# A change to a kernel

A Trainium2 kernel in Tile for eight cores. Each change is traced through the code before it is run; then its result is given, and at the end why.

## The inputs

From the reference program:

~~~python
D_MODEL = 1024
BATCH = 1
SEQ = 1024
DEPTH = 1
N_META = 16
D_MIX = D_MODEL
D_LRU = D_MIX // 2
D_CC = D_MIX - D_LRU
LRU_HEADS = 8
LRU_HEAD_DIM = D_LRU // LRU_HEADS
CC_GROUPS = 8
LRU_CONV_W = 4
CC_CONV_W = 31
LRU_C = 8.0
D_FF = 4 * D_MODEL
EPS = 1e-6
kernel_name = "hymba_style_rglru_conformer_conv_hybrid"
_first_inputs = setup_float32
_narrow_inputs = setup_float32
~~~

The reference program's inputs, by name, type and shape, before any split over the cores:

~~~text
x: bfloat16 [1, 1024, 1024]
meta_tokens: bfloat16 [16, 1024]
norm_mix_g: bfloat16 [1, 1024]
w_in: bfloat16 [1, 1024, 2048]
lru_conv_w: bfloat16 [1, 4, 512]
lru_conv_b: bfloat16 [1, 512]
lru_gate_a_w: bfloat16 [1, 8, 64, 64]
lru_gate_a_b: bfloat16 [1, 512]
lru_gate_x_w: bfloat16 [1, 8, 64, 64]
lru_gate_x_b: bfloat16 [1, 512]
lru_a_param: bfloat16 [1, 512]
cc_conv_w: bfloat16 [1, 31, 512]
cc_conv_b: bfloat16 [1, 512]
cc_ln_g: bfloat16 [1, 512]
cc_ln_b: bfloat16 [1, 512]
out_norm_lru_g: bfloat16 [1, 512]
out_norm_cc_g: bfloat16 [1, 512]
w_out: bfloat16 [1, 1024, 1024]
norm_mlp_g: bfloat16 [1, 1024]
w_mlp_up: bfloat16 [1, 1024, 4096]
w_mlp_down: bfloat16 [1, 4096, 1024]
norm_final_g: bfloat16 [1024]
~~~

## The kernel

This version passes the check below. Lines that stand in the diff are not repeated here, as marked.

~~~python
import numpy as np
# ... lines 2 to 11 stand in the diff
NT = 128
W = H + NT
# ... lines 14 to 27 stand in the diff
        tab[r, :, 0] = 1.0 if r == 0 else 0.0
# ... lines 29 to 118 stand in the diff
        nc.vector.tensor_scalar(sp2[:], apc, -1.0, 0.0, ALU.mult, ALU.max)
# ... lines 120 to 189 stand in the diff
        q = sb.tile([128, 4, NS], F32, name="q")
        nc.scalar.activation(q[:], tr[:], ACT.Sqrt)
        av = sb.tile([128, 4, NS], F32, name="av")
# ... lines 193 to 198 stand in the diff
        hl = sb.tile([128, 4, NS], F32, name="hl")
        ca = sb.tile([128, 4, NT], F32, name="ca")
# ... lines 201 to 343 stand in the diff
~~~

## The check

Each version is built for the chip and then run in the instruction-level simulator with its race detector on. The run must end, and the outputs must be finite and agree with the reference within bounds. A version can fail by a data race, a semaphore race, a deadlock, NaN or inf, wrong values, a read of memory that it has not written, or a refusal by the build. The simulator fills memory that was never written with NaN and refuses most reads of bytes that still belong to an earlier tile. Tile gives a tile its slot at its first write; tiles of one tag take their slots in the order in which the code first writes them, while other ready work may be reordered; a deadlock over slots is found when the kernel is built. The race detector takes semaphore waits and drains, with what follows from them, as order. Queue order serves between TensorE's matmuls and transposes, except in the row-tile case below; on another engine it does not order a compute instruction's write after an earlier compute instruction's read, whatever the distance. It also counts as data races, when nothing orders them, two engines on one PSUM bank and 32-partition quadrant, reads included; two matmuls from different row tiles of one tiling mode into one bank and quadrant; and two Pool instructions in which different Q7 cores both read or both write the same 16 partitions, the cores being counted from each operand's start partition. A wait on an engine's compute instruction covers its earlier compute instructions. Most reads of SBUF or PSUM bytes last written under another tensor's name are refused, padding included.

## Change 1, to the kernel above

~~~diff
--- before.py
+++ after.py
@@ -2,10 +2,12 @@
 import concourse.bass as bass
 import concourse.tile as tile
 from concourse import mybir
+from concourse.libnrt import CoreAddress, get_dma_mask_from_physical, logical_to_physical_core_id
 F32 = mybir.dt.float32
 BF16 = mybir.dt.bfloat16
 ALU = mybir.AluOpType
 ACT = mybir.ActivationFunctionType
+ENG = mybir.EngineType
 GROUP = [list(range(8))]
 EPS = 1e-6
 H = 32
@@ -14,14 +16,15 @@
 LO = 16
 NS = W - LO
 def input_shard_spec():
-    return {}
+    return {"w_mlp_up": (None, None, "hbm"), "w_mlp_down": (None, "hbm", None)}
+def peer(arm, rank):
+    me = logical_to_physical_core_id(arm.logical, arm.node_id_4)
+    to = logical_to_physical_core_id(arm.logical - arm.logical % 8 + rank, arm.node_id_4)
+    a = CoreAddress.from_physical(to)
+    return a.pnc, a.rid, get_dma_mask_from_physical(me, to)
 def kernel(tc, ins, outs):
     nc = tc.nc
     out = outs[0]
-    w_in = ins["w_in"][0]
-    w_out = ins["w_out"][0]
-    w_up = ins["w_mlp_up"][0]
-    w_dn = ins["w_mlp_down"][0]
     x = ins["x"][0]
     tab = np.zeros((8, 128, 16), np.float32)
     for r in range(8):
@@ -29,90 +32,157 @@
         tab[r, :, 1] = 0.0 if r == 0 else 1.0
         if r:
             tab[r, :, 2 + r - 1] = 1.0
+        tab[r, 0:32, 10] = 0.0 if r == 0 else 1.0
+        tab[r, 48:64, 10] = 1.0 if r == 0 else 0.0
     tab_d = nc.inline_tensor(tab, name="core_tab")
-    eye_d = nc.inline_tensor(np.eye(128, dtype=np.float32), name="eye_tab")
-    pid = nc.sync.partition_id()
-    with tc.sbuf_pool(name="sb", bufs=1) as sb, tc.psum_pool(name="ps", bufs=1) as ps:
+    with tc.sbuf_pool(name="sb", bufs=1) as sb, tc.psum_pool(name="ps", bufs=1) as ps, \
+            tc.manual_schedule(engines={ENG.PE, ENG.Activation, ENG.DVE, ENG.Pool, ENG.SP}):
         xo = sb.tile([128, 1024], BF16, name="xo")
-        xh = sb.tile([H, 1024], BF16, name="xh")
-        xm = sb.tile([H, 1024], BF16, name="xm")
+        xhm = sb.tile([64, 1024], BF16, name="xhm")
         ctab = sb.tile([128, 16], F32, name="ctab")
+        wi = sb.tile([128, 8, 2048], BF16, name="wi", tag="wi")
+        rowa = sb.tile([24, 128], BF16, name="rowa")
+        rowb = sb.tile([24, 128], BF16, name="rowb")
+        cw = sb.tile([31, 512], BF16, name="cw")
+        lw = sb.tile([4, 512], BF16, name="lw")
+        cbr = sb.tile([1, 512], BF16, name="cbr")
+        gw = sb.tile([128, 2, 4, 64], BF16, name="gw")
+        wo = sb.tile([128, 8, 1024], BF16, name="wo")
+        up = sb.tile([128, 8, 2048], BF16, name="up")
+        dn = sb.tile([128, 16, 1024], BF16, name="dn")
+        wi_d = ins["w_in"][0].rearrange("(k p) c -> p k c", p=128)
+        up_d = ins["w_mlp_up"][0].rearrange("(k p) c -> p k c", p=128)
+        dn_d = ins["w_mlp_down"][0].rearrange("(k p) c -> p k c", p=128)
+        va = [("norm_mix_g", 8), ("lru_conv_b", 4), ("lru_gate_a_b", 4), ("lru_gate_x_b", 4), ("lru_a_param", 4)]
+        vb = [("cc_ln_g", 4), ("cc_ln_b", 4), ("out_norm_lru_g", 4), ("out_norm_cc_g", 4), ("norm_mlp_g", 8)]
+        place = {}
+        for t, vs in ((rowa, va), (rowb, vb)):
+            o = 0
+            for n, c in vs:
+                place[n] = (t, o, c)
+                o += c
+        def vec_load(eng, n):
+            t, o, c = place[n]
+            eng.dma_start(out=t[o:o + c, :], in_=ins[n][0].rearrange("(a p) -> a p", p=128))
+        def wi_load(eng, g, k0, k1):
+            eng.dma_start(out=wi[:, k0:k1, g * 512:(g + 1) * 512], in_=wi_d[:, k0:k1, g * 512:(g + 1) * 512])
+        nc.vector.memset(xhm[32:64, :], 0.0)
+        wi_load(nc.scalar, 0, 0, 2)
+        vec_load(nc.scalar, "norm_mix_g")
+        nc.scalar.dma_start(out=xhm[48:64, :], in_=ins["meta_tokens"][:, :])
+        nc.scalar.dma_start(out=lw[:], in_=ins["lru_conv_w"][0])
+        pid = nc.sync.partition_id()
+        nc.sync.dma_start(out=xo[:], in_=x[bass.ds(pid * 128, 128), :])
+        nc.sync.dma_start(out=xhm[0:32, :], in_=x[bass.ds(((pid + 7) % 8) * 128 + 96, H), :])
+        nc.sync.dma_start(out=ctab[:], in_=tab_d[bass.ds(pid, 1), :, :].rearrange("o p f -> (o p) f"))
+        wi_load(nc.sync, 0, 2, 8)
         eye = sb.tile([128, 128], F32, name="eye")
         eyeb = sb.tile([128, 128], BF16, name="eyeb")
-        nc.sync.dma_start(out=xo[:], in_=x[bass.ds(pid * 128, 128), :])
-        nc.sync.dma_start(out=xh[:], in_=x[bass.ds(((pid + 7) % 8) * 128 + 96, H), :])
-        nc.sync.dma_start(out=ctab[:], in_=tab_d[bass.ds(pid, 1), :, :].rearrange("o p f -> (o p) f"))
-        nc.vector.memset(xm[:], 0.0)
-        nc.scalar.dma_start(out=xm[16:32, :], in_=ins["meta_tokens"][:, :])
-        nc.scalar.dma_start(out=eye[:], in_=eye_d[:, :])
-        wi = sb.tile([128, 8, 2048], BF16, name="wi", tag="wi")
-        wi_d = w_in.rearrange("(k p) c -> p k c", p=128)
-        for g in (0, 3, 2, 1):
-            nc.sync.dma_start(out=wi[:, :, g * 512:(g + 1) * 512], in_=wi_d[:, :, g * 512:(g + 1) * 512])
-        rows = sb.tile([80, 128], BF16, name="rows")
-        vec = [("norm_mix_g", 8), ("lru_conv_b", 4), ("lru_gate_a_b", 4), ("lru_gate_x_b", 4), ("lru_a_param", 4),
-               ("cc_conv_b", 4), ("cc_ln_g", 4), ("cc_ln_b", 4), ("out_norm_lru_g", 4), ("out_norm_cc_g", 4),
-               ("norm_mlp_g", 8)]
-        col = {}
-        o = 0
-        for i, (n, c) in enumerate(vec):
-            eng = nc.scalar if i % 2 == 0 else nc.gpsimd
-            eng.dma_start(out=rows[o:o + c, :], in_=ins[n][0].rearrange("(a p) -> a p", p=128))
-            col[n] = o
-            o += c
-        cw = sb.tile([31, 512], BF16, name="cw")
-        lw = sb.tile([4, 512], BF16, name="lw")
+        ones = sb.tile([128, 512], BF16, name="ones")
+        zeros = sb.tile([128, 512], BF16, name="zeros")
+        nhalf = sb.tile([128, 2], F32, name="nhalf")
+        eps = sb.tile([128, 1], F32, name="eps")
+        ga = sb.tile([128, 4, 128], BF16, name="ga")
+        gx = sb.tile([128, 4, 128], BF16, name="gx")
+        ss = sb.tile([128, 2], F32, name="ss")
+        nc.vector.memset(ones[:], 1.0)
+        nc.gpsimd.affine_select(out=eyeb[:], in_=ones[:, 0:128], pattern=[[-1, 128]], compare_op=ALU.is_equal,
+                                fill=0.0, base=0, channel_multiplier=1)
+        for i, n in enumerate(("lru_gate_a_w", "lru_gate_x_w")):
+            nc.gpsimd.dma_start(out=gw[:, i, :, :], in_=ins[n][0].rearrange("(c e) i j -> (e i) c j", e=2))
+        for n in ("lru_conv_b", "lru_gate_a_b", "lru_gate_x_b", "lru_a_param"):
+            vec_load(nc.gpsimd, n)
         nc.gpsimd.dma_start(out=cw[:], in_=ins["cc_conv_w"][0])
-        nc.gpsimd.dma_start(out=lw[:], in_=ins["lru_conv_w"][0])
-        nrow = o
-        cbr = sb.tile([1, 512], BF16, name="cbr")
-        nc.gpsimd.dma_start(out=cbr[:], in_=ins["cc_conv_b"][:, :])
-        gates = []
-        for n in ("lru_gate_a_w", "lru_gate_x_w"):
-            t = sb.tile([128, 4, 128], BF16, name="bd_" + n)
-            nc.vector.memset(t[:], 0.0)
-            src = ins[n][0].rearrange("(c e) i j -> e i c j", e=2)
-            nc.scalar.dma_start(out=t[0:64, :, 0:64], in_=src[0])
-            nc.scalar.dma_start(out=t[64:128, :, 64:128], in_=src[1])
-            gates.append(t)
-        ga, gx = gates
-        wo = sb.tile([128, 8, 1024], BF16, name="wo")
-        nc.sync.dma_start(out=wo[:], in_=w_out.rearrange("(k p) c -> p k c", p=128))
-        up = []
-        up_d = w_up.rearrange("(k p) c -> p k c", p=128)
-        for j in range(8):
-            t = sb.tile([128, 8, 512], BF16, name=f"up{j}", tag="up", bufs=2)
-            nc.sync.dma_start(out=t[:], in_=up_d[:, :, j * 512:(j + 1) * 512])
-            up.append(t)
-        gfb = sb.tile([128, 1024], BF16, name="gfb")
-        nc.scalar.dma_start(out=gfb[:], in_=ins["norm_final_g"][:].rearrange("(o d) -> o d", o=1).broadcast_to([128, 1024]))
-        nc.vector.tensor_copy(eyeb[:], eye[:])
-        nhalf = sb.tile([128, 1], F32, name="nhalf")
+        nc.vector.memset(zeros[:], 0.0)
         nc.vector.memset(nhalf[:], -0.5)
-        ones = sb.tile([128, 128], BF16, name="ones")
-        nc.vector.memset(ones[:], 1.0)
-        zeros = sb.tile([128, 128], F32, name="zeros")
-        nc.vector.memset(zeros[:], 0.0)
-        def rsqrt(dst, src, scale, p=128):
+        nc.vector.memset(eps[:], EPS)
+        nc.vector.memset(ss[:], 1.0)
+        nc.vector.memset(ga[:], 0.0)
+        nc.vector.memset(gx[:], 0.0)
+        nc.vector.tensor_copy(eye[:], eyeb[:])
+        sel0 = sb.tile([64, H], F32, name="sel0")
+        nc.vector.tensor_tensor(sel0[:], eyeb[0:64, 0:32], eyeb[0:64, 32:64], ALU.add)
+        wi_load(nc.sync, 3, 0, 8)
+        nc.sync.dma_start(out=cbr[:], in_=ins["cc_conv_b"][:, :])
+        for n in ("cc_ln_g", "cc_ln_b", "out_norm_lru_g", "out_norm_cc_g", "norm_mlp_g"):
+            vec_load(nc.sync, n)
+        wi_load(nc.sync, 2, 0, 8)
+        wi_load(nc.sync, 1, 0, 8)
+        nc.sync.dma_start(out=wo[:], in_=ins["w_out"][0].rearrange("(k p) c -> p k c", p=128))
+        for j in range(2):
+            nc.sync.dma_start(out=up[:, :, j * 1024:(j + 1) * 1024], in_=up_d[:, :, j * 1024:(j + 1) * 1024])
+        for j in range(2):
+            nc.sync.dma_start(out=dn[:, j * 8:(j + 1) * 8, :], in_=dn_d[:, j * 8:(j + 1) * 8, :])
+        def rsqrt(dst, src, scale, p=128, n=1):
             nc.gpsimd.tensor_scalar(dst, src, scale, EPS, ALU.mult, ALU.add)
-            nc.gpsimd.tensor_tensor(dst, dst, nhalf[0:p, :], ALU.pow)
-        pt = ps.tile([128, nrow], BF16, name="pt_rows", tag="tp", bufs=2)
-        nc.tensor.transpose(pt[:], rows[0:nrow, :], eyeb[0:nrow, 0:nrow])
-        cols = sb.tile([128, nrow], F32, name="cols")
-        nc.vector.tensor_copy(cols[:], pt[:])
-        ptw = ps.tile([128, 4, 36], BF16, name="pt_cw", tag="tp", bufs=2)
+            nc.gpsimd.tensor_tensor(dst, dst, nhalf[0:p, 0:n], ALU.pow)
+        def bank(name, tag, shape=(128, 512), dt=F32):
+            return ps.tile(list(shape), dt, name=name, tag=tag, bufs={"mm": 4, "tp": 2, "acc": 2}[tag])
+        junk = sb.tile([128, 1024], BF16, name="junk")
+        junk2 = sb.tile([64, 1024], BF16, name="junk2", tag="gfb")
+        xnT = sb.tile([128, 8, W], BF16, name="xnT")
+        rs = sb.tile([128, 2], F32, name="rs")
+        xno = sb.tile([128, 1024], BF16, name="xno", tag="xno")
+        sel = sb.tile([64, H], BF16, name="sel")
+        nc.scalar.activation(junk[:], xo[:], ACT.Square, accum_out=ss[:, 0:1])
+        nc.vector.scalar_tensor_tensor(junk2[:], xhm[:], 1.0, xhm[:], ALU.mult, ALU.mult, accum_out=ss[0:64, 1:2])
+        rsqrt(rs[:], ss[:], 1.0 / 1024, 128, 2)
+        gfb = sb.tile([128, 1024], BF16, name="gfb", tag="gfb")
+        nc.sync.dma_start(out=gfb[:], in_=ins["norm_final_g"][:].rearrange("(o d) -> o d", o=1).broadcast_to([128, 1024]))
+        nc.vector.tensor_scalar(xno[:], xo[:], rs[:, 0:1], None, ALU.mult)
+        nc.vector.tensor_scalar(sel[:], sel0[:], rs[0:64, 1:2], ctab[0:64, 10:11], ALU.mult, ALU.mult)
+        cola = sb.tile([128, 24], F32, name="cola")
+        colb = sb.tile([128, 24], F32, name="colb")
+        def cv(n, i=0, k=1):
+            t, o, c = place[n]
+            return (cola if t is rowa else colb)[:, o + i:o + i + k]
+        pg = bank("pg", "mm", (128, 8), BF16)
+        nc.tensor.transpose(pg[:], rowa[0:8, :], eyeb[0:8, 0:8])
+        nc.vector.tensor_copy(cola[:, 0:8], pg[:])
+        pto = bank("pto", "tp", (128, 8, 128), BF16)
+        pth = bank("pth", "tp", (128, 8, H), F32)
+        for k in range(8):
+            nc.tensor.transpose(pto[:, k, :], xno[:, k * 128:(k + 1) * 128], eyeb[:])
+        for k in range(8):
+            nc.tensor.matmul(pth[:, k, :], xhm[:, k * 128:(k + 1) * 128], sel[:], start=True, stop=True)
+        nc.vector.tensor_tensor(xnT[:, 0:4, H:W], pto[:, 0:4, :], cv("norm_mix_g", 0, 4).unsqueeze(2).broadcast_to([128, 4, 128]), ALU.mult)
+        for k in range(4, 8):
+            nc.scalar.mul(xnT[:, k, H:W], pto[:, k, :], cv("norm_mix_g", k))
+        nc.vector.tensor_tensor(xnT[:, :, 0:H], pth[:], cv("norm_mix_g", 0, 8).unsqueeze(2).broadcast_to([128, 8, H]), ALU.mult)
+        def project(g, c, lo, name):
+            p = bank(name, "mm")
+            base = g * 512
+            for k in range(8):
+                nc.tensor.matmul(p[:, 0:W - lo], wi[:, k, base + c * 128:base + (c + 1) * 128], xnT[:, k, lo:W],
+                                 start=(k == 0), stop=(k == 7))
+            return p
+        pta = bank("pta", "tp", (128, 24), BF16)
+        nc.tensor.transpose(pta[:], rowa[:], eyeb[0:24, 0:24])
+        ptw = bank("ptw", "tp", (128, 4, 36), BF16)
+        for c in range(4):
+            nc.tensor.transpose(ptw[:, c, 32:36], lw[:, c * 128:(c + 1) * 128], eyeb[0:4, 0:4])
         for c in range(4):
             nc.tensor.transpose(ptw[:, c, 0:31], cw[:, c * 128:(c + 1) * 128], eyeb[0:31, 0:31])
-            nc.tensor.transpose(ptw[:, c, 32:36], lw[:, c * 128:(c + 1) * 128], eyeb[0:4, 0:4])
+        nc.vector.tensor_copy(cola[:, 8:24], pta[:, 8:24])
+        lcol = sb.tile([128, 4, 4], F32, name="lcol")
+        nc.vector.tensor_copy(lcol[:], ptw[:, :, 32:36])
         wcol = sb.tile([128, 4, 31], F32, name="wcol")
         nc.vector.tensor_scalar(wcol[:], ptw[:, :, 0:31], 0.5, None, ALU.mult)
-        lcol = sb.tile([128, 4, 4], F32, name="lcol")
-        nc.vector.tensor_copy(lcol[:], ptw[:, :, 32:36])
-        def cv(n, i=0):
-            return cols[:, col[n] + i:col[n] + i + 1]
-        apc = cols[:, col["lru_a_param"]:col["lru_a_param"] + 4]
+        ld = sb.tile([128, 4, 4, 128], BF16, name="ld")
+        cd = sb.tile([128, 4, 31, 128], BF16, name="cd", tag="cd")
+        for c in range(4):
+            nc.gpsimd.affine_select(
+                out=cd[:, c, :, :], in_=wcol[:, c, :].unsqueeze(2).broadcast_to([128, 31, 128]),
+                pattern=[[0, 31], [-1, 128]], compare_op=ALU.is_equal, fill=0.0, base=0, channel_multiplier=1)
+        for c in range(4):
+            for k in range(4):
+                nc.vector.tensor_scalar(ld[:, c, k, :], eyeb[:], lcol[:, c, k:k + 1], None, ALU.mult)
+        for i, t in enumerate((ga, gx)):
+            nc.vector.tensor_copy(t[0:64, :, 0:64], gw[0:64, i, :, :])
+            nc.vector.tensor_copy(t[64:128, :, 64:128], gw[64:128, i, :, :])
         sp2 = sb.tile([128, 4], F32, name="sp2")
         spa = sb.tile([128, 4], F32, name="spa")
+        apc = cv("lru_a_param", 0, 4)
         nc.scalar.activation(spa[:], apc, ACT.Abs)
         nc.scalar.activation(spa[:], spa[:], ACT.Exp, scale=-1.0)
         nc.scalar.activation(spa[:], spa[:], ACT.Ln, bias=1.0)
@@ -120,70 +190,36 @@
         nc.vector.tensor_tensor(sp2[:], sp2[:], spa[:], ALU.add)
         nc.vector.tensor_scalar(sp2[:], sp2[:], 2.0, None, ALU.mult)
         hb = sb.tile([128, 8], F32, name="hb")
-        nc.vector.tensor_scalar(hb[:], cols[:, col["lru_gate_a_b"]:col["lru_gate_a_b"] + 8], 0.5, None, ALU.mult)
-        ld = sb.tile([128, 4, 4, 128], BF16, name="ld")
-        cd = sb.tile([128, 4, 31, 128], BF16, name="cd")
-        for c in range(4):
-            for k in range(4):
-                nc.vector.tensor_scalar(ld[:, c, k, :], eyeb[:], lcol[:, c, k:k + 1], None, ALU.mult)
-        for c in range(4):
-            if c % 2 == 0:
-                for k in range(31):
-                    nc.vector.tensor_scalar(cd[:, c, k, :], eyeb[:], wcol[:, c, k:k + 1], None, ALU.mult)
-            else:
-                nc.gpsimd.affine_select(
-                    out=cd[:, c, :, :], in_=wcol[:, c, :].unsqueeze(2).broadcast_to([128, 31, 128]),
-                    pattern=[[0, 31], [-1, 128]], compare_op=ALU.is_equal, fill=0.0, base=0, channel_multiplier=1)
-        m0, m1 = ctab[0:H, 0:1], ctab[0:H, 1:2]
-        xhs = sb.tile([H, 1024], BF16, name="xhs")
-        nc.vector.tensor_scalar(xh[:], xh[:], m1, None, ALU.mult)
-        nc.vector.scalar_tensor_tensor(xhs[:], xm[:], m0, xh[:], ALU.mult, ALU.add)
-        junk = sb.tile([128, 1024], BF16, name="junk")
-        xnT = sb.tile([128, 8, W], BF16, name="xnT")
-        def norm_rows(src, p, name):
-            ss = sb.tile([p, 1], F32, name="ss" + name)
-            nc.scalar.activation(junk[0:p, :], src[:], ACT.Square, accum_out=ss[:])
-            rs = sb.tile([p, 1], F32, name="rs" + name)
-            rsqrt(rs[:], ss[:], 1.0 / 1024, p)
-            xn = sb.tile([p, 1024], BF16, name="xn" + name)
-            nc.vector.tensor_scalar(xn[:], src[:], rs[:], None, ALU.mult)
-            return xn
-        xno = norm_rows(xo, 128, "o")
-        xnh = norm_rows(xhs, H, "h")
-        gmix = cols[:, col["norm_mix_g"]:col["norm_mix_g"] + 8]
-        pto = ps.tile([128, 8, 128], BF16, name="pto", tag="tp", bufs=2)
-        for k in range(8):
-            nc.tensor.transpose(pto[:, k, :], xno[:, k * 128:(k + 1) * 128], eyeb[:])
-        pth = ps.tile([128, 8, H], BF16, name="pth", tag="tp", bufs=2)
-        for k in range(8):
-            nc.tensor.transpose(pth[:, k, :], xnh[:, k * 128:(k + 1) * 128], eyeb[0:H, 0:H])
-        nc.vector.tensor_tensor(xnT[:, :, H:W], pto[:], gmix.unsqueeze(2).broadcast_to([128, 8, 128]), ALU.mult)
-        nc.vector.tensor_tensor(xnT[:, :, 0:H], pth[:], gmix.unsqueeze(2).broadcast_to([128, 8, H]), ALU.mult)
-        def project(base, c, lo, name):
-            p = ps.tile([128, 512], F32, name=name, tag="mm", bufs=4)
-            for k in range(8):
-                nc.tensor.matmul(p[:, 0:W - lo], wi[:, k, base + c * 128:base + (c + 1) * 128], xnT[:, k, lo:W],
-                                 start=(k == 0), stop=(k == 7))
-            return p
-        xl = sb.tile([128, 4, W], BF16, name="xl")
+        nc.vector.tensor_scalar(hb[:], cv("lru_gate_a_b", 0, 8), 0.5, None, ALU.mult)
+        xl = sb.tile([128, 4, W], BF16, name="xl", tag="xl")
         xc = sb.tile([128, 4, NS], BF16, name="xc")
         tr = sb.tile([128, 4, NS], F32, name="tr")
         ti = sb.tile([128, 4, NS], F32, name="ti")
+        tg = sb.tile([128, 4, W], F32, name="tg", tag="tg")
+        cT = sb.tile([128, 4, W], BF16, name="cT")
         for c in range(4):
             p = project(0, c, 0, "p_xl")
             nc.scalar.copy(xl[:, c, :], p[:, 0:W])
-        for c in range(4):
-            p = ps.tile([128, 512], F32, name="p_lc", tag="mm", bufs=4)
+        def g_part(c):
+            p = project(3, c, 0, "p_g")
+            nc.scalar.activation(tg[:, c, :], p[:, 0:W], ACT.Tanh, scale=0.5)
+        g_part(0)
+        for c in range(4):
+            p = bank("p_lc", "mm")
             for k in range(4):
                 nc.tensor.matmul(p[:, 0:NS], ld[:, c, k, :], xl[:, c, LO - 3 + k:LO - 3 + k + NS], start=(k == 0), stop=(k == 3))
             nc.vector.tensor_scalar(xc[:, c, :], p[:, 0:NS], cv("lru_conv_b", c), None, ALU.add)
-            pa = ps.tile([128, 512], F32, name="p_ga", tag="mm", bufs=4)
+        g_part(1)
+        for c in range(4):
+            pa = bank("p_ga", "acc")
             nc.tensor.matmul(pa[:, 0:NS], ga[:, c, :], xc[:, c, :], start=True, stop=True)
             nc.scalar.activation(tr[:, c, :], pa[:, 0:NS], ACT.Tanh, bias=hb[:, c:c + 1], scale=0.5)
-            px = ps.tile([128, 512], F32, name="p_gx", tag="mm", bufs=4)
+            px = bank("p_gx", "acc")
             nc.tensor.matmul(px[:, 0:NS], gx[:, c, :], xc[:, c, :], start=True, stop=True)
             nc.scalar.activation(ti[:, c, :], px[:, 0:NS], ACT.Tanh, bias=hb[:, 4 + c:5 + c], scale=0.5)
             nc.scalar.activation(tr[:, c, :], tr[:, c, :], ACT.Tanh, bias=sp2[:, c:c + 1], scale=sp2[:, c:c + 1])
+        g_part(2)
+        g_part(3)
         u = sb.tile([128, 4, NS], F32, name="u")
         nc.vector.tensor_scalar(u[:], tr[:], 1.0, None, ALU.add)
         nc.vector.reciprocal(u[:], u[:])
@@ -193,6 +229,9 @@
         nc.vector.tensor_scalar(av[:], u[:], 2.0, -1.0, ALU.mult, ALU.add)
         bv = sb.tile([128, 4, NS], F32, name="bv")
         nc.vector.scalar_tensor_tensor(bv[:], ti[:], 1.0, xc[:], ALU.add, ALU.mult)
+        for c in range(4):
+            p = project(2, c, 0, "p_v")
+            nc.vector.scalar_tensor_tensor(cT[:, c, :], tg[:, c, :], 1.0, p[:, 0:W], ALU.add, ALU.mult)
         nc.vector.tensor_tensor(u[:], u[:], q[:], ALU.mult)
         nc.vector.tensor_tensor(bv[:], bv[:], u[:], ALU.mult)
         nc.vector.tensor_scalar(bv[:, :, 0:16], bv[:, :, 0:16], ctab[:, 0:1], None, ALU.mult)
@@ -201,143 +240,194 @@
         carry = sb.tile([128, 8], F32, name="carry")
         for c in range(4):
             nc.vector.tensor_tensor_scan(hl[:, c, :], av[:, c, :], bv[:, c, :], 0.0, ALU.mult, ALU.add)
-            nc.vector.tensor_tensor_scan(ca[:, c, :], av[:, c, 16:NS], zeros[:], 1.0, ALU.mult, ALU.add)
+            nc.vector.tensor_tensor_scan(ca[:, c, :], av[:, c, 16:NS], zeros[:, 0:NT], 1.0, ALU.mult, ALU.add)
         nc.vector.tensor_scalar(carry[:, 0:4], ca[:, :, NT - 1], ctab[:, 1:2], None, ALU.mult)
         nc.vector.tensor_copy(carry[:, 4:8], hl[:, :, NS - 1])
-        ptc = ps.tile([8, 128], F32, name="ptc", tag="tp", bufs=2)
+        pcv = bank("pcv", "acc")
+        nc.tensor.matmul(pcv[:], ones[0:1, 0:128], cbr[:], start=True, stop=False, skip_group_check=True)
+        def conv(c):
+            for k in range(31):
+                nc.tensor.matmul(pcv[:, c * 128:(c + 1) * 128], cT[:, c, 2 + k:2 + k + NT], cd[:, c, k, :],
+                                 start=False, stop=(k == 30), skip_group_check=True)
+        conv(0)
+        conv(1)
+        conv(2)
+        ptc = bank("ptc", "tp", (8, 128))
         nc.tensor.transpose(ptc[:], carry[:], eye[:])
         csend = sb.tile([8, 128], F32, name="csend")
         nc.vector.tensor_copy(csend[:], ptc[:])
         crecv = sb.tile([8, 8, 128], F32, name="crecv")
-        with tc.collective(replica_groups=GROUP, shared_outs=[crecv[:]], sems=1) as cc:
+        hT = sb.tile([128, 8, NT], BF16, name="hT", tag="xno")
+        hTp = sb.tile([128, 8, NT], BF16, name="hTp")
+        precv = sb.tile([128, 1024], F32, name="precv")
+        with tc.collective(replica_groups=GROUP, shared_outs=[crecv[:], hTp[:], precv[:]], sems=3) as cc:
             inc = cc.remote_dma_broadcast_einops(crecv[:], csend[:], remote_sem=cc.sems[0], repeat="R p f -> S p R f")
             cc.wait_inc(cc.sems[0], inc, acquire=[crecv[:]])
-        ptr_ = ps.tile([128, 8, 8], F32, name="ptr_", tag="tp", bufs=2)
-        for r in range(8):
-            nc.tensor.transpose(ptr_[:, r, :], crecv[:, r, :], eye[0:8, 0:8])
-        cr = sb.tile([128, 2, 4, 8], F32, name="cr")
-        nc.vector.tensor_copy(cr[:], ptr_[:].rearrange("p r (t c) -> p t c r", t=2))
-        st = sb.tile([128, 4, 8], F32, name="st")
-        nc.vector.tensor_tensor_scan(st[:].rearrange("p a b -> p (a b)"), cr[:, 0, :, :].rearrange("p a b -> p (a b)"),
-                                     cr[:, 1, :, :].rearrange("p a b -> p (a b)"), 0.0, ALU.mult, ALU.add)
-        nc.vector.tensor_tensor(st[:], st[:], ctab[:, 2:10].unsqueeze(1).broadcast_to([128, 4, 8]), ALU.mult)
-        cin = sb.tile([128, 4], F32, name="cin")
-        nc.vector.tensor_reduce(cin[:], st[:], mybir.AxisListType.X, ALU.add)
-        tg = sb.tile([128, 4, W], F32, name="tg")
-        cT = sb.tile([128, 4, W], BF16, name="cT")
-        for c in range(4):
-            p = project(1536, c, 0, "p_g")
-            nc.scalar.activation(tg[:, c, :], p[:, 0:W], ACT.Tanh, scale=0.5)
-        for c in range(4):
-            p = project(1024, c, 0, "p_v")
-            nc.vector.scalar_tensor_tensor(cT[:, c, :], tg[:, c, :], 1.0, p[:, 0:W], ALU.add, ALU.mult)
-        pcv = ps.tile([128, 512], F32, name="pcv", tag="acc", bufs=2)
-        nc.tensor.matmul(pcv[:], ones[0:1, :], cbr[:], start=True, stop=False, skip_group_check=True)
-        for c in range(4):
-            for k in range(31):
-                nc.tensor.matmul(pcv[:, c * 128:(c + 1) * 128], cT[:, c, 2 + k:2 + k + NT], cd[:, c, k, :],
-                                 start=False, stop=(k == 30), skip_group_check=True)
-        bst = sb.tile([128, 6], F32, name="bst")
-        mv = sb.tile([128, 2], F32, name="mv")
-        rln = sb.tile([128, 1], F32, name="rln")
-        nc.vector.bn_stats(bst[:], pcv[:])
-        nc.vector.bn_aggr(mv[:], bst[:])
-        rsqrt(rln[:], mv[:, 1:2], 1.0)
-        z = sb.tile([128, 512], BF16, name="z")
-        nc.vector.tensor_scalar(z[:], pcv[:], mv[:, 0:1], rln[:], ALU.subtract, ALU.mult)
-        ptz = ps.tile([128, 4, 128], BF16, name="ptz", tag="tp", bufs=2)
-        yc = sb.tile([128, 4, NT], BF16, name="yc")
-        for c in range(4):
-            nc.tensor.transpose(ptz[:, c, :], z[:, c * 128:(c + 1) * 128], eyeb[:])
-        for c in range(4):
-            nc.scalar.activation(yc[:, c, :], ptz[:, c, :], ACT.Silu, bias=cv("cc_ln_b", c), scale=cv("cc_ln_g", c))
-        gl = sb.tile([128, 4, NT], BF16, name="gl")
-        for c in range(4):
-            p = project(512, c, H, "p_gl")
-            nc.scalar.activation(gl[:, c, :], p[:, 0:NT], ACT.Gelu_apprx_tanh)
-        yl = sb.tile([128, 4, NT], BF16, name="yl")
-        for c in range(4):
-            nc.vector.scalar_tensor_tensor(hl[:, c, 16:NS], ca[:, c, :], cin[:, c:c + 1], hl[:, c, 16:NS], ALU.mult, ALU.add)
-        nc.vector.tensor_tensor(yl[:], hl[:, :, 16:NS], gl[:], ALU.mult)
-        def out_norm(y, gname, name):
-            y2 = sb.tile([128, 4, NT], BF16, name="y2" + name)
-            nc.scalar.activation(y2[:], y[:], ACT.Square)
-            pss = ps.tile([128, 1], F32, name="pss", tag="tp", bufs=2)
+            conv(3)
+            bst = sb.tile([128, 6], F32, name="bst")
+            mv = sb.tile([128, 2], F32, name="mv")
+            rln = sb.tile([128, 1], F32, name="rln")
+            nc.vector.bn_stats(bst[:], pcv[:])
+            nc.vector.bn_aggr(mv[:], bst[:])
+            rsqrt(rln[:], mv[:, 1:2], 1.0)
+            late2 = sb.tile([128, 4 * 31 * 128], BF16, name="late2", tag="cd")
+            rTo = late2[:, 0:2048].rearrange("p (b t) -> p b t", t=NT)
+            rTp = late2[:, 2048:4096].rearrange("p (b t) -> p b t", t=NT)
+            z = late2[:, 4096:4608]
+            h1b = late2[:, 4608:5632]
+            ob = late2[:, 5632:6656]
+            yg_ = {n: late2[:, 6656 + i * 512:7168 + i * 512].rearrange("p (c t) -> p c t", t=NT) for i, n in enumerate("lc")}
+            y2_ = {n: late2[:, 7680 + i * 512:8192 + i * 512].rearrange("p (c t) -> p c t", t=NT) for i, n in enumerate("lc")}
+            nc.vector.tensor_scalar(z[:], pcv[:], mv[:, 0:1], rln[:], ALU.subtract, ALU.mult)
+            gl = sb.tile([128, 4, NT], F32, name="gl", tag="tg")
             for c in range(4):
-                nc.tensor.matmul(pss[:], y2[:, c, :], ones[:, 0:1], start=(c == 0), stop=(c == 3))
-            r = sb.tile([128, 1], F32, name="ry" + name)
-            rcp = sb.tile([128, 1], F32, name="ryc" + name)
-            nc.vector.tensor_copy(rcp[:], pss[:])
-            rsqrt(r[:], rcp[:], 1.0 / 512)
-            yg = sb.tile([128, 4, NT], BF16, name="yg" + name)
+                p = project(1, c, H, "p_gl")
+                nc.scalar.activation(gl[:, c, :], p[:, 0:NT], ACT.Gelu_apprx_tanh)
+            ptb = bank("ptb", "tp", (128, 24), BF16)
+            nc.tensor.transpose(ptb[:], rowb[:], eyeb[0:24, 0:24])
+            nc.vector.tensor_copy(colb[:], ptb[:])
+            ptr_ = bank("ptr_", "tp", (128, 8, 8))
+            for r in range(8):
+                nc.tensor.transpose(ptr_[:, r, :], crecv[:, r, :], eye[0:8, 0:8])
+            cr = sb.tile([128, 2, 4, 8], F32, name="cr")
+            nc.vector.tensor_copy(cr[:], ptr_[:].rearrange("p r (t c) -> p t c r", t=2))
+            st = sb.tile([128, 4, 8], F32, name="st")
+            nc.vector.tensor_tensor_scan(st[:].rearrange("p a b -> p (a b)"), cr[:, 0, :, :].rearrange("p a b -> p (a b)"),
+                                         cr[:, 1, :, :].rearrange("p a b -> p (a b)"), 0.0, ALU.mult, ALU.add)
+            nc.vector.tensor_tensor(st[:], st[:], ctab[:, 2:10].unsqueeze(1).broadcast_to([128, 4, 8]), ALU.mult)
+            cin = sb.tile([128, 4], F32, name="cin")
+            nc.vector.tensor_reduce(cin[:], st[:], mybir.AxisListType.X, ALU.add)
+            yl = sb.tile([128, 4, NT], BF16, name="yl")
             for c in range(4):
-                nc.vector.tensor_scalar(yg[:, c, :], y[:, c, :], cv(gname, c), None, ALU.mult)
-            return yg, r
-        ygl, rl = out_norm(yl, "out_norm_lru_g", "l")
-        ygc, rc = out_norm(yc, "out_norm_cc_g", "c")
-        h1 = sb.tile([128, 1024], F32, name="h1")
-        t1 = sb.tile([128, 1024], F32, name="t1")
-        for hf in range(2):
-            p = ps.tile([128, 512], F32, name="p_ol", tag="acc", bufs=2)
+                nc.vector.scalar_tensor_tensor(hl[:, c, 16:NS], ca[:, c, :], cin[:, c:c + 1], hl[:, c, 16:NS], ALU.mult, ALU.add)
+            nc.vector.tensor_tensor(yl[:], hl[:, :, 16:NS], gl[:], ALU.mult)
+            ptz = bank("ptz", "tp", (128, 4, 128), BF16)
+            yc = sb.tile([128, 4, NT], BF16, name="yc", tag="xl")
             for c in range(4):
-                nc.tensor.matmul(p[:], ygl[:, c, :], wo[:, c, hf * 512:(hf + 1) * 512], start=(c == 0), stop=(c == 3))
-            nc.vector.scalar_tensor_tensor(t1[:, hf * 512:(hf + 1) * 512], p[:], rl[:], xo[:, hf * 512:(hf + 1) * 512], ALU.mult, ALU.add)
-        h1b = sb.tile([128, 1024], BF16, name="h1b")
-        s1 = sb.tile([128, 2], F32, name="s1")
-        for hf in range(2):
-            p = ps.tile([128, 512], F32, name="p_oc", tag="mm", bufs=4)
-            hs = slice(hf * 512, (hf + 1) * 512)
+                nc.tensor.transpose(ptz[:, c, :], z[:, c * 128:(c + 1) * 128], eyeb[:])
             for c in range(4):
-                nc.tensor.matmul(p[:], ygc[:, c, :], wo[:, 4 + c, hs], start=(c == 0), stop=(c == 3))
-            nc.vector.scalar_tensor_tensor(h1b[:, hs], p[:], rc[:], t1[:, hs], ALU.mult, ALU.add)
-            nc.vector.scalar_tensor_tensor(h1[:, hs], p[:], rc[:], t1[:, hs], ALU.mult, ALU.add)
-            nc.scalar.activation(junk[:, hs], h1[:, hs], ACT.Square, accum_out=s1[:, hf:hf + 1])
-        s2 = sb.tile([128, 1], F32, name="s2")
-        nc.vector.tensor_tensor(s2[:], s1[:, 0:1], s1[:, 1:2], ALU.add)
-        nc.vector.tensor_scalar(s2[:], s2[:], 1.0 / 1024, EPS, ALU.mult, ALU.add)
-        nc.vector.reciprocal(s2[:], s2[:])
-        hT = sb.tile([128, 8, NT], BF16, name="hT")
-        pht = ps.tile([128, 8, 128], BF16, name="pht", tag="tp", bufs=2)
-        for k in range(8):
-            nc.tensor.transpose(pht[:, k, :], h1b[:, k * 128:(k + 1) * 128], eyeb[:])
-            if k % 2:
-                nc.vector.tensor_scalar(hT[:, k, :], pht[:, k, :], cv("norm_mlp_g", k), None, ALU.mult)
-            else:
-                nc.scalar.mul(hT[:, k, :], pht[:, k, :], cv("norm_mlp_g", k))
-        dn_d = w_dn.rearrange("(k p) c -> p k c", p=128)
-        rT = sb.tile([128, 32, NT], BF16, name="rT")
-        pd = [ps.tile([128, 512], F32, name=f"pd{hf}", tag="acc", bufs=2) for hf in range(2)]
-        dn = []
-        for j in range(8):
-            d = sb.tile([128, 4, 1024], BF16, name=f"dn{j}", tag="dn", bufs=1)
-            nc.sync.dma_start(out=d[:], in_=dn_d[:, j * 4:(j + 1) * 4, :])
-            dn.append(d)
-        for j in range(8):
-            p = ps.tile([128, 512], F32, name="p_up", tag="mm", bufs=4)
-            for b in range(4):
-                hid = j * 512 + b * 128
-                for k in range(8):
-                    nc.tensor.matmul(p[:, b * 128:(b + 1) * 128], up[j][:, k, b * 128:(b + 1) * 128], hT[:, k, :], start=(k == 0), stop=(k == 7))
-            rr = sb.tile([128, 512], F32, name="rr", bufs=2)
-            nc.scalar.activation(rr[:], p[:], ACT.Relu)
-            nc.vector.tensor_tensor(rT[:, j * 4:(j + 1) * 4, :].rearrange("p a b -> p (a b)"), rr[:], rr[:], ALU.mult)
-        for j in range(8):
-            for b in range(4):
+                nc.scalar.activation(yc[:, c, :], ptz[:, c, :], ACT.Silu, bias=cv("cc_ln_b", c), scale=cv("cc_ln_g", c))
+            def gain(y, gname, name):
+                yg = yg_[name]
+                for c in range(4):
+                    nc.vector.tensor_scalar(yg[:, c, :], y[:, c, :], cv(gname, c), None, ALU.mult)
+                return yg
+            def out_norm(y, name):
+                y2 = y2_[name]
+                nc.scalar.activation(y2[:], y[:], ACT.Square)
+                pss = bank("pss", "tp", (128, 1))
+                for c in range(4):
+                    nc.tensor.matmul(pss[:], y2[:, c, :], ones[:, 0:1], start=(c == 0), stop=(c == 3))
+                r = sb.tile([128, 1], F32, name="ry" + name)
+                rcp = sb.tile([128, 1], F32, name="ryc" + name)
+                nc.vector.tensor_copy(rcp[:], pss[:])
+                rsqrt(r[:], rcp[:], 1.0 / 512)
+                return r
+            ygl = gain(yl, "out_norm_lru_g", "l")
+            ygc = gain(yc, "out_norm_cc_g", "c")
+            po = [bank(f"po{hf}", "acc") for hf in range(2)]
+            for hf in range(2):
+                for c in range(4):
+                    nc.tensor.matmul(po[hf][:], ygl[:, c, :], wo[:, c, hf * 512:(hf + 1) * 512], start=(c == 0), stop=(c == 3))
+            rl = out_norm(yl, "l")
+            late = sb.tile([128, 8, 1024], F32, name="late", tag="wi")
+            h1, t1, hg, psend, rr2 = (late[:, i, :] for i in range(5))
+            HF = [slice(0, 512), slice(512, 1024)]
+            for hf in range(2):
+                nc.vector.scalar_tensor_tensor(t1[:, HF[hf]], po[hf][:], rl[:], xo[:, HF[hf]], ALU.mult, ALU.add)
+            rc = out_norm(yc, "c")
+            qo = [bank(f"qo{hf}", "mm") for hf in range(2)]
+            for hf in range(2):
+                for c in range(4):
+                    nc.tensor.matmul(qo[hf][:], ygc[:, c, :], wo[:, 4 + c, HF[hf]], start=(c == 0), stop=(c == 3))
+            for hf in range(2):
+                nc.vector.scalar_tensor_tensor(h1b[:, HF[hf]], qo[hf][:], rc[:], t1[:, HF[hf]], ALU.mult, ALU.add)
+            pu = [bank(f"pu{j}", "mm") for j in range(2)]
+            for j in range(2):
+                nc.tensor.matmul(pu[j][:], ones[:, 0:128], zeros[:], start=True, stop=False, skip_group_check=True)
+            pht = bank("pht", "tp", (128, 8, 128), BF16)
+            for k in range(8):
+                nc.tensor.transpose(pht[:, k, :], h1b[:, k * 128:(k + 1) * 128], eyeb[:])
+                if k % 2:
+                    nc.vector.tensor_scalar(hT[:, k, :], pht[:, k, :], cv("norm_mlp_g", k), None, ALU.mult)
+                else:
+                    nc.scalar.mul(hT[:, k, :], pht[:, k, :], cv("norm_mlp_g", k))
+            for hf in range(2):
+                nc.vector.scalar_tensor_tensor(h1[:, HF[hf]], qo[hf][:], rc[:], t1[:, HF[hf]], ALU.mult, ALU.add)
+            for arm in tc.SwitchCoreId([ENG.Pool], n=128):
+                pnc, rid, mask = peer(arm, (arm.logical % 8) ^ 1)
+                cc.remote_dma(hTp[:], hT[:], remote_sem=cc.sems[1], pid=pnc, routing_id=rid, dma_engine_mask=mask)
+                cc.wait_inc(cc.sems[1], bin(mask).count("1"), acquire=[hTp[:]])
+            s1 = sb.tile([128, 2], F32, name="s1")
+            s2 = sb.tile([128, 1], F32, name="s2")
+            def up_tile(p, j, src, k0, k1, zeroed):
+                for b in range(4):
+                    hid = j * 512 + b * 128
+                    for k in range(k0, k1):
+                        nc.tensor.matmul(p[:, b * 128:(b + 1) * 128], up[:, k, hid:hid + 128], src[:, k, :],
+                                         start=(k == 0 and not zeroed), stop=(k == 7), skip_group_check=True)
+            def act_tile(p, j, dst):
+                rr = rr2[:, (j % 2) * 512:(j % 2 + 1) * 512]
+                nc.scalar.activation(rr[:], p[:], ACT.Relu)
+                nc.vector.tensor_tensor(dst[:, j * 4:(j + 1) * 4, :].rearrange("p a b -> p (a b)"), rr[:], rr[:], ALU.mult)
+            for j in range(2):
+                up_tile(pu[j], j, hT, 0, 4, True)
+            for j in range(2):
+                up_tile(pu[j], j, hT, 4, 8, True)
+                act_tile(pu[j], j, rTo)
+            for hf in range(2):
+                nc.scalar.activation(junk[:, HF[hf]], h1[:, HF[hf]], ACT.Square, accum_out=s1[:, hf:hf + 1])
+            nc.vector.tensor_tensor(s2[:], s1[:, 0:1], s1[:, 1:2], ALU.add)
+            nc.vector.tensor_scalar(s2[:], s2[:], 1.0 / 1024, EPS, ALU.mult, ALU.add)
+            nc.vector.reciprocal(s2[:], s2[:])
+            for j in range(2, 4):
+                p = bank("p_up", "mm")
+                up_tile(p, j, hT, 0, 8, False)
+                act_tile(p, j, rTo)
+            for j in range(4):
+                p = bank("p_up", "mm")
+                up_tile(p, j, hTp, 0, 8, False)
+                act_tile(p, j, rTp)
+            pd = [bank(f"pd{hf}", "acc") for hf in range(2)]
+            for b in range(16):
                 for hf in range(2):
-                    nc.tensor.matmul(pd[hf][:], rT[:, j * 4 + b, :], dn[j][:, b, hf * 512:(hf + 1) * 512],
-                                     start=(j == 0 and b == 0), stop=(j == 7 and b == 3))
-        sf = sb.tile([128, 2], F32, name="sf")
-        for hf in range(2):
-            hs = slice(hf * 512, (hf + 1) * 512)
-            nc.vector.scalar_tensor_tensor(h1[:, hs], pd[hf][:], s2[:], h1[:, hs], ALU.mult, ALU.add)
-            nc.scalar.activation(junk[:, hs], h1[:, hs], ACT.Square, accum_out=sf[:, hf:hf + 1])
+                    nc.tensor.matmul(pd[hf][:], rTp[:, b, :], dn[:, b, HF[hf]], start=(b == 0), stop=(b == 15))
+            nc.scalar.copy(psend[:, HF[0]], pd[0][:])
+            nc.vector.tensor_copy(psend[:, HF[1]], pd[1][:])
+            for arm in tc.SwitchCoreId([ENG.Pool], n=128):
+                pnc, rid, mask = peer(arm, (arm.logical % 8) ^ 1)
+                cc.remote_dma(precv[:], psend[:], remote_sem=cc.sems[2], pid=pnc, routing_id=rid, dma_engine_mask=mask)
+                cc.wait_inc(cc.sems[2], bin(mask).count("1"), acquire=[precv[:]])
+        CS = [slice(0, 512), slice(512, 768), slice(768, 1024)]
+        pw = [bank("pw0", "tp"), bank("pw1", "tp"), bank("pw2", "mm")]
+        for i, s in enumerate(CS):
+            n = s.stop - s.start
+            for b in range(16):
+                nc.tensor.matmul(pw[i][:, 0:n], rTo[:, b, :], dn[:, b, s], start=(b == 0), stop=(b == 15))
+        nc.vector.scalar_tensor_tensor(h1[:], precv[:], s2[:], h1[:], ALU.mult, ALU.add)
+        sf = sb.tile([128, 3], F32, name="sf")
+        for i, s in enumerate(CS):
+            nc.vector.scalar_tensor_tensor(h1[:, s], pw[i][:, 0:s.stop - s.start], s2[:], h1[:, s], ALU.mult, ALU.add)
+            nc.scalar.activation(junk[:, s], h1[:, s], ACT.Square, accum_out=sf[:, i:i + 1])
+            nc.vector.tensor_tensor(hg[:, s], h1[:, s], gfb[:, s], ALU.mult)
         rf = sb.tile([128, 1], F32, name="rf")
-        nc.vector.tensor_tensor(rf[:], sf[:, 0:1], sf[:, 1:2], ALU.add)
+        nc.vector.tensor_reduce(rf[:], sf[:], mybir.AxisListType.X, ALU.add)
         rsqrt(rf[:], rf[:], 1.0 / 1024)
-        ob = sb.tile([128, 1024], BF16, name="ob")
-        nc.vector.scalar_tensor_tensor(ob[:], h1[:], rf[:], gfb[:], ALU.mult, ALU.mult)
-        allo = sb.tile([128, 8, 1024], BF16, name="allo", tag="wi")
-        with tc.collective(replica_groups=GROUP, shared_outs=[allo[:]], sems=1) as cc:
-            inc = cc.remote_dma_broadcast_einops(allo[:], ob[:], remote_sem=cc.sems[0], repeat="R p f -> S p R f")
-            cc.wait_inc(cc.sems[0], inc, acquire=[allo[:]])
-        nc.sync.dma_start(out=out[0].rearrange("(r p) d -> p r d", p=128), in_=allo[:])
+        nc.vector.tensor_scalar(ob[:, 0:576], hg[:, 0:576], rf[:], None, ALU.mult)
+        nc.scalar.mul(ob[:, 576:1024], hg[:, 576:1024], rf[:])
+        nc.sync.dma_start(out=out[0, 0:128, :], in_=ob[:])
+        with tc.collective(replica_groups=GROUP, shared_outs=[wo[:]], sems=1) as cc:
+            for arm in tc.SwitchCoreId([ENG.Pool], n=128):
+                me = arm.logical % 8
+                total = 0
+                for r in range(1, 8):
+                    a = logical_to_physical_core_id(arm.logical - me + r, arm.node_id_4)
+                    b = logical_to_physical_core_id(arm.logical - me, arm.node_id_4)
+                    total += bin(get_dma_mask_from_physical(a, b)).count("1")
+                if me:
+                    pnc, rid, mask = peer(arm, 0)
+                    cc.remote_dma(wo[:, me, :], ob[:], remote_sem=cc.sems[0], pid=pnc, routing_id=rid, dma_engine_mask=mask)
+                else:
+                    cc.wait_entry_barrier(synchronizes=[wo[:]])
+                    cc.wait_inc(cc.sems[0], total, acquire=[wo[:]])
+        nc.sync.dma_start(out=out[0, 128:1024, :].rearrange("(r p) d -> p r d", p=128), in_=wo[:, 1:8, :])
~~~

### Trace

1. Hunks in order.
- Imports, `ENG`, `input_shard_spec` (up and down split over "hbm"), `peer`.
- `ctab` gains column 10.
- The preload is rewritten under `manual_schedule`: `xhm`, `rowa`/`rowb`, `gw`, and whole `wi`, `up`, `dn` tiles.
- The halo goes through a selection matmul. Gate diagonals come from `gw`, and every `cd` comes from Pool.
- Projections are reordered. `hl` and `ca` stay, and `conv(0..2)` runs before the carry send.
- One collective has three semaphores: `crecv`, `hTp`, `precv`.
- Tags reused: `cd`→`late2`, `wi`→`late`, `xno`→`hT`, `tg`→`gl`, `xl`→`yc`, `gfb`→`junk2` then `gfb`.
- The final gather goes into `wo` of rank 0.

2. Is there space? Bytes per partition:
- Through `dn`: xo 2048, xhm 2048, ctab 64, wi 32768, rows 512, cw/lw/cbr 3072, gw 1024, wo 16384, up 32768, dn 32768; total 123456.
- Through `xno`: eye, eyeb, ones, zeros 2816, small 96, ga/gx 2048, sel0 128, junk 2048, gfb 2048, xnT 2560, rs 32, xno 2048; total 137280.
- Through `cd`: sel and columns 256, lcol 64, wcol 512, ld 4096, cd 31744; total 173952.
- Through `precv`: sp2/spa/hb 96, xl 1280, xc 1152, tr/ti 4608, tg 2560, cT 1280, u/q/av/bv 9216, hl 2304, ca 2048, carry 32, csend 512, crecv 4096, hTp 2048, precv 4096; total 209280.
- The rest is about 1792, giving about 211072.

The Trainium skill's SBUF page puts the usable size near 208 KiB, which is 212992. It fits by about 1.9 KB.

3. PSUM: mm 4, tp 2 and acc 2 make 8 banks. `qo0`, `qo1`, `pu0`, `pu1` hold all four mm slots. The next `p_up` needs `qo0`, whose last reader is the `h1` line, written earlier. `po0` and `po1` follow the last `p_gx` and `pcv`; `z` reads `pcv` first. `pd` follows the `t1` reads. No slot waits on a later instruction.

4. Is the halo right? `sel0[p,j]` is 1 for p=j and for p=32+j. On rank 0, column 10 keeps rows 48..63, so j=16..31 take the meta tokens. On rank 3, rows 0..31 are kept. Rows 32..47 come from `memset(xhm[32:64, :], 0.0)`, so rs there is about 1000, finite, times zero. `ss[64:128, 1]` is 1.0 from its memset. `pth` uses 1024 bytes. Each k starts and stops its own columns, so clearing bits for the bank loses no partial sum.

5. Column vectors: va is 8+4+4+4+4=24 and vb is 4·4+8=24. `rowa[0:8]` has its own DMA before `pg`. `cv("lru_gate_a_b", 0, 8)` reads columns 12..19, both gate biases. In `ptw`, the odd 31-column transpose zeroes only column 31, which no line reads; columns 32:36 survive.

6. Gates: `(c e) i j -> (e i) c j` puts e=0 on partitions 0..63 and e=1 on 64..127. The copies keep these partitions, and the memsets precede them. Closed.

7. Reused tags. `late2` is first written by `z`, which needs `pcv` after `conv(3)`, the last reader of `cd`; its highest index, 7680+1024=8704, is below 15872. `late` is first written at `t1`, after `project(1, ...)`, the last reader of `wi`. `hT` comes after the `pto` transposes, and `gl` after the `p_v` reads of `tg`. `gfb` is loaded after `junk2`'s only write. All are in program order.

8. Accumulation in `pu`: `ones` × `zeros` with `start=True` writes the whole bank. Then k=0..3 and k=4..7 come with `start=False`, so every column's bit is set and the sums add onto zero. In `p_up`, b=0 runs k=0..7 to its end before b=1 starts, so the clear by b=1 harms nothing.

9. Does Pool deadlock? In the first collective's block its order is: broadcast carry, wait, `rln`, `rl`, `rc`, send `hT`, wait, send `psend`, wait. The carry send needs `ptc` after `conv(2)`, needing nothing after the wait. `hT` needs `rl` and `rc`, issued earlier. `psend` needs `hTp`, acquired earlier. Each core sends before it waits, and each exchange has its own semaphore.

10. Operands of the exchanges. `hTp` is BF16 [128, 8, 128], and `hT` matches in shape and dtype. `crecv` is F32, as is `csend`. For the third: `precv = sb.tile([128, 1024], F32, name="precv")`, against `late = sb.tile([128, 8, 1024], BF16, name="late", tag="wi")` and `h1, t1, hg, psend, rr2 = (late[:, i, :] for i in range(5))`. So `psend` is [128, 1024] BF16, 2048 bytes per partition, while `precv` is 4096.

11. Could that be meant? `t1`, `h1` and `rr` were F32 tiles before. `h1b` is a separate BF16 version of the same expression as `h1`, which has no purpose if `h1` is BF16 too. An F32 [128, 8, 1024] would fill wi's 32768 bytes exactly. The dtype looks out of step with its users.

12. What follows? `cc.remote_dma(precv[:], psend[:], ...)` has equal element counts and unequal dtypes. The DMA page ties a cast during DMA to the GpSimd software path; a remote copy between cores is described as moving bytes, and the Trainium skill does not say that one may cast. A byte copy would fill half of each `precv` row, and `h1[:] = precv*s2 + h1` would read the rest unwritten. A builder that compares source with destination refuses the line first. A permitted cast would leave only BF16 rounding in `h1`, `psend` and `rr2`, perhaps within the bounds.

13. The remaining places. `ob` on each rank is written in two disjoint halves by DVE and ACT. Rank 0 waits for the sum of seven senders' mask counts. Other ranks copy their weights from `wo` into rows 128..1023 of their own `out`; whether the check reads outputs of cores other than 0 is not on the page. `pw` uses tp, tp, mm, each within one bank.

14. Weighing: the one disagreement found is F32 `precv` against BF16 `psend`. It is met at build, on every schedule. The forecast is a refusal by the build over the mismatched remote copy; the next likeliest result is a pass through a silent cast.

Verdict before the run: the build refuses it (chance of passing: 27 in 100).

### Result

The version passed the check.

## Why change 1 passed

A near version was refused by the build:

~~~text
ValueError: Not enough space for pool "sb" with 250.125 kb per partition, max_allocated=0 in MemoryType.SB. There was 207.8740234375 kb per partition left
Pool allocated at kernel.py:48
~~~

From that version to this one (the hunks that bear on the fault; one other is left out):

~~~diff
--- before.py
+++ after.py
@@ -41,5 +41,5 @@
         xhm = sb.tile([64, 1024], BF16, name="xhm")
         ctab = sb.tile([128, 16], F32, name="ctab")
-        wi = sb.tile([128, 8, 2048], BF16, name="wi")
+        wi = sb.tile([128, 8, 2048], BF16, name="wi", tag="wi")
         rowa = sb.tile([24, 128], BF16, name="rowa")
         rowb = sb.tile([24, 128], BF16, name="rowb")
@@ -51,5 +51,4 @@
         up = sb.tile([128, 8, 2048], BF16, name="up")
         dn = sb.tile([128, 16, 1024], BF16, name="dn")
-        gfb = sb.tile([128, 1024], BF16, name="gfb")
         wi_d = ins["w_in"][0].rearrange("(k p) c -> p k c", p=128)
         up_d = ins["w_mlp_up"][0].rearrange("(k p) c -> p k c", p=128)
@@ -122,12 +120,14 @@
             return ps.tile(list(shape), dt, name=name, tag=tag, bufs={"mm": 4, "tp": 2, "acc": 2}[tag])
         junk = sb.tile([128, 1024], BF16, name="junk")
-        junk2 = sb.tile([64, 1024], BF16, name="junk2")
+        junk2 = sb.tile([64, 1024], BF16, name="junk2", tag="gfb")
         xnT = sb.tile([128, 8, W], BF16, name="xnT")
         rs = sb.tile([128, 2], F32, name="rs")
-        xno = sb.tile([128, 1024], BF16, name="xno")
+        xno = sb.tile([128, 1024], BF16, name="xno", tag="xno")
         sel = sb.tile([64, H], BF16, name="sel")
         nc.scalar.activation(junk[:], xo[:], ACT.Square, accum_out=ss[:, 0:1])
         nc.vector.scalar_tensor_tensor(junk2[:], xhm[:], 1.0, xhm[:], ALU.mult, ALU.mult, accum_out=ss[0:64, 1:2])
         rsqrt(rs[:], ss[:], 1.0 / 1024, 128, 2)
+        gfb = sb.tile([128, 1024], BF16, name="gfb", tag="gfb")
+        nc.sync.dma_start(out=gfb[:], in_=ins["norm_final_g"][:].rearrange("(o d) -> o d", o=1).broadcast_to([128, 1024]))
         nc.vector.tensor_scalar(xno[:], xo[:], rs[:, 0:1], None, ALU.mult)
         nc.vector.tensor_scalar(sel[:], sel0[:], rs[0:64, 1:2], ctab[0:64, 10:11], ALU.mult, ALU.mult)
@@ -170,5 +170,5 @@
         nc.vector.tensor_scalar(wcol[:], ptw[:, :, 0:31], 0.5, None, ALU.mult)
         ld = sb.tile([128, 4, 4, 128], BF16, name="ld")
-        cd = sb.tile([128, 4, 31, 128], BF16, name="cd")
+        cd = sb.tile([128, 4, 31, 128], BF16, name="cd", tag="cd")
         for c in range(4):
             nc.gpsimd.affine_select(
@@ -192,9 +192,9 @@
         hb = sb.tile([128, 8], F32, name="hb")
         nc.vector.tensor_scalar(hb[:], cv("lru_gate_a_b", 0, 8), 0.5, None, ALU.mult)
-        xl = sb.tile([128, 4, W], BF16, name="xl")
+        xl = sb.tile([128, 4, W], BF16, name="xl", tag="xl")
         xc = sb.tile([128, 4, NS], BF16, name="xc")
         tr = sb.tile([128, 4, NS], F32, name="tr")
         ti = sb.tile([128, 4, NS], F32, name="ti")
-        tg = sb.tile([128, 4, W], F32, name="tg")
+        tg = sb.tile([128, 4, W], F32, name="tg", tag="tg")
         cT = sb.tile([128, 4, W], BF16, name="cT")
         for c in range(4):
@@ -258,7 +258,6 @@
         nc.vector.tensor_copy(csend[:], ptc[:])
         crecv = sb.tile([8, 8, 128], F32, name="crecv")
-        hT = sb.tile([128, 8, NT], BF16, name="hT")
+        hT = sb.tile([128, 8, NT], BF16, name="hT", tag="xno")
         hTp = sb.tile([128, 8, NT], BF16, name="hTp")
-        psend = sb.tile([128, 1024], F32, name="psend")
         precv = sb.tile([128, 1024], F32, name="precv")
         with tc.collective(replica_groups=GROUP, shared_outs=[crecv[:], hTp[:], precv[:]], sems=3) as cc:
@@ -272,7 +271,14 @@
             nc.vector.bn_aggr(mv[:], bst[:])
             rsqrt(rln[:], mv[:, 1:2], 1.0)
-            z = sb.tile([128, 512], BF16, name="z")
+            late2 = sb.tile([128, 4 * 31 * 128], BF16, name="late2", tag="cd")
+            rTo = late2[:, 0:2048].rearrange("p (b t) -> p b t", t=NT)
+            rTp = late2[:, 2048:4096].rearrange("p (b t) -> p b t", t=NT)
+            z = late2[:, 4096:4608]
+            h1b = late2[:, 4608:5632]
+            ob = late2[:, 5632:6656]
+            yg_ = {n: late2[:, 6656 + i * 512:7168 + i * 512].rearrange("p (c t) -> p c t", t=NT) for i, n in enumerate("lc")}
+            y2_ = {n: late2[:, 7680 + i * 512:8192 + i * 512].rearrange("p (c t) -> p c t", t=NT) for i, n in enumerate("lc")}
             nc.vector.tensor_scalar(z[:], pcv[:], mv[:, 0:1], rln[:], ALU.subtract, ALU.mult)
-            gl = sb.tile([128, 4, NT], F32, name="gl")
+            gl = sb.tile([128, 4, NT], F32, name="gl", tag="tg")
             for c in range(4):
                 p = project(1, c, H, "p_gl")
@@ -297,5 +303,5 @@
             nc.vector.tensor_tensor(yl[:], hl[:, :, 16:NS], gl[:], ALU.mult)
             ptz = bank("ptz", "tp", (128, 4, 128), BF16)
-            yc = sb.tile([128, 4, NT], BF16, name="yc")
+            yc = sb.tile([128, 4, NT], BF16, name="yc", tag="xl")
             for c in range(4):
                 nc.tensor.transpose(ptz[:, c, :], z[:, c * 128:(c + 1) * 128], eyeb[:])
@@ -303,10 +309,10 @@
                 nc.scalar.activation(yc[:, c, :], ptz[:, c, :], ACT.Silu, bias=cv("cc_ln_b", c), scale=cv("cc_ln_g", c))
             def gain(y, gname, name):
-                yg = sb.tile([128, 4, NT], BF16, name="yg" + name)
+                yg = yg_[name]
                 for c in range(4):
                     nc.vector.tensor_scalar(yg[:, c, :], y[:, c, :], cv(gname, c), None, ALU.mult)
                 return yg
             def out_norm(y, name):
-                y2 = sb.tile([128, 4, NT], BF16, name="y2" + name)
+                y2 = y2_[name]
                 nc.scalar.activation(y2[:], y[:], ACT.Square)
                 pss = bank("pss", "tp", (128, 1))
@@ -325,7 +331,6 @@
                     nc.tensor.matmul(po[hf][:], ygl[:, c, :], wo[:, c, hf * 512:(hf + 1) * 512], start=(c == 0), stop=(c == 3))
             rl = out_norm(yl, "l")
-            h1 = sb.tile([128, 1024], F32, name="h1")
-            t1 = sb.tile([128, 1024], F32, name="t1")
-            h1b = sb.tile([128, 1024], BF16, name="h1b")
+            late = sb.tile([128, 8, 1024], F32, name="late", tag="wi")
+            h1, t1, hg, psend, rr2 = (late[:, i, :] for i in range(5))
             HF = [slice(0, 512), slice(512, 1024)]
             for hf in range(2):
@@ -356,6 +361,4 @@
             s1 = sb.tile([128, 2], F32, name="s1")
             s2 = sb.tile([128, 1], F32, name="s2")
-            rTo = sb.tile([128, 16, NT], BF16, name="rTo")
-            rTp = sb.tile([128, 16, NT], BF16, name="rTp")
             def up_tile(p, j, src, k0, k1, zeroed):
                 for b in range(4):
@@ -365,5 +368,5 @@
                                          start=(k == 0 and not zeroed), stop=(k == 7), skip_group_check=True)
             def act_tile(p, j, dst):
-                rr = sb.tile([128, 512], F32, name="rr", bufs=2)
+                rr = rr2[:, (j % 2) * 512:(j % 2 + 1) * 512]
                 nc.scalar.activation(rr[:], p[:], ACT.Relu)
                 nc.vector.tensor_tensor(dst[:, j * 4:(j + 1) * 4, :].rearrange("p a b -> p (a b)"), rr[:], rr[:], ALU.mult)
@@ -404,5 +407,4 @@
         nc.vector.scalar_tensor_tensor(h1[:], precv[:], s2[:], h1[:], ALU.mult, ALU.add)
         sf = sb.tile([128, 3], F32, name="sf")
-        hg = sb.tile([128, 1024], F32, name="hg")
         for i, s in enumerate(CS):
             nc.vector.scalar_tensor_tensor(h1[:, s], pw[i][:, 0:s.stop - s.start], s2[:], h1[:, s], ALU.mult, ALU.add)
@@ -412,9 +414,8 @@
         nc.vector.tensor_reduce(rf[:], sf[:], mybir.AxisListType.X, ALU.add)
         rsqrt(rf[:], rf[:], 1.0 / 1024)
-        ob = sb.tile([128, 1024], BF16, name="ob")
         nc.vector.tensor_scalar(ob[:, 0:576], hg[:, 0:576], rf[:], None, ALU.mult)
         nc.scalar.mul(ob[:, 576:1024], hg[:, 576:1024], rf[:])
         nc.sync.dma_start(out=out[0, 0:128, :], in_=ob[:])
-        with tc.collective(replica_groups=GROUP, shared_outs=[wi[:]], sems=1) as cc:
+        with tc.collective(replica_groups=GROUP, shared_outs=[wo[:]], sems=1) as cc:
             for arm in tc.SwitchCoreId([ENG.Pool], n=128):
                 me = arm.logical % 8
@@ -426,6 +427,7 @@
                 if me:
                     pnc, rid, mask = peer(arm, 0)
-                    cc.remote_dma(wi[:, me, 0:1024], ob[:], remote_sem=cc.sems[0], pid=pnc, routing_id=rid, dma_engine_mask=mask)
+                    cc.remote_dma(wo[:, me, :], ob[:], remote_sem=cc.sems[0], pid=pnc, routing_id=rid, dma_engine_mask=mask)
                 else:
-                    cc.wait_inc(cc.sems[0], total, acquire=[wi[:]])
-        nc.sync.dma_start(out=out[0, 128:1024, :].rearrange("(r p) d -> p r d", p=128), in_=wi[:, 1:8, 0:1024])
+                    cc.wait_entry_barrier(synchronizes=[wo[:]])
+                    cc.wait_inc(cc.sems[0], total, acquire=[wo[:]])
+        nc.sync.dma_start(out=out[0, 128:1024, :].rearrange("(r p) d -> p r d", p=128), in_=wo[:, 1:8, :])
~~~

Space is where this most easily breaks. All-new tiles for the late stage do not fit; the near version's message gives 250.125 KiB against 207.874 KiB. This version saves 45056 bytes, 44 KiB:
- `late` in `wi`'s slot replaces 20480 (`h1`, `t1`, `hg`, `psend`, the two `rr`).
- `late2` in `cd`'s slot replaces 17408 (`rTo`, `rTp`, `z`, `h1b`, `ob`, the `yg` and `y2` tiles).
- The tags `gfb`, `xno`, `tg` and `xl` save 7168.

The result is 206.125 KiB, about 1.75 KiB under the limit. The deciding rule, from the message and code, is that the pool's slots must fit.

The reuse is sound because each successor is first written after its predecessor's last reader in program order: `t1` after `project(1, c, H, "p_gl")`, and `z` after `conv(3)`. `late` is F32 [128, 8, 1024], exactly `wi`'s 32768 bytes, and its rows are F32, so `psend` matches `precv`.

Since `late` now occupies `wi`'s slot, the final gather moved to `wo`, last read by the `qo` matmuls. Rank 0's arm, which sends nothing, now calls `cc.wait_entry_barrier(synchronizes=[wo[:]])`. What happens without it was not run; the near version stopped earlier, at the build.

On a chip. No chip run of this version is shown, and a pass in the simulator leaves that open.

The trace in hindsight. Step 10 misquoted the code: it gave `late` as BF16, but the printed line is `late = sb.tile([128, 8, 1024], F32, name="late", tag="wi")`. Steps 11, 12 and 14 rest on that. Step 11 even computed that an F32 tile fills the slot exactly, without rereading the line. `psend` is F32 like `precv`, so no cast exists; `h1b` has its purpose as the BF16 copy for the transposes.

Step 2's 211072 bytes is right: it equals 206.125 KiB, the near version's 250.125 less 44. Its limit was slightly high, since the message gives 207.874 KiB, so the margin is about 1.75 KiB.

Step 9 listed each wait as a Pool stop. By default `cc.wait_inc` executes nothing and holds later accesses of its `acquire=` buffers; the absence of a deadlock still stands.

No step visited `cc.wait_entry_barrier(synchronizes=[wo[:]])`, nor asked whether the remote writes over rank 0's weights come after rank 0's reads. Step 7's reuse order was right.

To carry over. When a change carves late tiles out of dead slots, read each carrier's dtype from its printed line, add up the slots in bytes, and check that the last reader of the old tile, remote writes included, comes before the first write of the new one.
